# A change to a kernel

A Trainium2 kernel in raw Bass. Each change is traced through the code before it is run; then its result is given, and at the end why.

## The inputs

From the reference program:

~~~python
D_MODEL = 1024
BATCH = 1
SEQ = 1024
DEPTH = 2
N_META = 16
HEAD_DIM = 64
N_HEADS = D_MODEL // HEAD_DIM
N_A_LAYERS = DEPTH // 2
N_B_LAYERS = DEPTH - N_A_LAYERS
DECAY_LORA = 64
ICLR_LORA = 64
VRES_LORA = 32
Q_BLOCK = 128
NORM_EPS = 1e-6
GN_EPS = 64e-5
A_IN_WIDTH = 4 * D_MODEL + DECAY_LORA + ICLR_LORA
kernel_name = "yoco_rwkv7_fox_hybrid"
_drawn_inputs = setup_inputs
def setup_inputs(seed: int = 0) -> dict:
    key = jax.random.key(seed)
    ks = iter(jax.random.split(key, 40))
    D, H, NA, NB = D_MODEL, N_HEADS, N_A_LAYERS, N_B_LAYERS
    def nrm(shape, scale):
        return scale * jax.random.normal(next(ks), shape, jnp.float32)
    def unif(shape):
        return jax.random.uniform(next(ks), shape, jnp.float32, 0.05, 0.95)
    return {
        "x": nrm((BATCH, SEQ, D), 1.0),
        "meta_tokens": nrm((N_META, D), 1.0),
        "a_norm": 1.0 + nrm((NA, D), 0.1),
        "a_w_in": nrm((NA, D, A_IN_WIDTH), D ** -0.5),
        "a_shift_mu": unif((NA, A_IN_WIDTH)),
        "a_vres_down": nrm((NA - 1, D, VRES_LORA), D ** -0.5),
        "a_vres_mu": unif((NA - 1, VRES_LORA)),
        "a_vres_up": nrm((NA - 1, VRES_LORA, D), VRES_LORA ** -0.5),
        "a_vres_bias": 0.5 + nrm((NA - 1, D), 0.1),
        "a_decay_up": nrm((NA, DECAY_LORA, D), 0.5 * DECAY_LORA ** -0.5),
        "a_decay_bias": -0.5 + nrm((NA, D), 0.5),
        "a_iclr_up": nrm((NA, ICLR_LORA, D), ICLR_LORA ** -0.5),
        "a_iclr_bias": nrm((NA, D), 0.1),
        "a_k_k": 0.85 + nrm((NA, D), 0.05),
        "a_k_a": 1.0 + nrm((NA, D), 0.05),
        "a_r_k": nrm((NA, D), 0.1),
        "a_gn_w": 1.0 + nrm((NA, D), 0.1),
        "a_gn_b": nrm((NA, D), 0.02),
        "a_w_out": nrm((NA, D, D), 0.5 * D ** -0.5),
        "kv_norm": 1.0 + nrm((D,), 0.1),
        "kv_w": nrm((D, 2 * D + H), D ** -0.5),
        "kv_f_bias": 3.0 + nrm((H,), 0.5),
        "k_norm": 1.0 + nrm((HEAD_DIM,), 0.1),
        "b_norm": 1.0 + nrm((NB, D), 0.1),
        "b_w_in": nrm((NB, D, 2 * D), D ** -0.5),
        "b_q_norm": 1.0 + nrm((NB, HEAD_DIM), 0.1),
        "b_w_out": nrm((NB, D, D), 0.5 * D ** -0.5),
    }
def setup_inputs(seed=0):
    import zlib
    import numpy as np
    out = dict(_drawn_inputs(seed))
    spreads = {}
    factors = {'meta_tokens': 3.75,
     'a_decay_up': 3.6,
     'a_iclr_bias': 5.31,
     'a_k_k': 8.0,
     'a_k_a': 4.152,
     'a_gn_b': 8.0,
     'kv_norm': 4.775,
     'kv_f_bias': 2.835,
     'k_norm': 8.0,
     'b_norm': 4.862,
     'b_q_norm': 7.581}
    for name, (base, spread) in spreads.items():
        noise = np.random.default_rng([zlib.crc32(name.encode()), seed]).standard_normal(out[name].shape)
        drawn = base * np.exp(spread * noise) if base else spread * noise
        out[name] = __import__('jax').numpy.asarray(drawn.astype(out[name].dtype))
    for name, factor in factors.items():
        out[name] = (out[name] * factor).astype(out[name].dtype)
    return out
~~~

## The kernel

This version passes the check below. Parts that the changes do not touch are left out, as marked.

~~~python
from contextlib import ExitStack
import numpy as np
import concourse.bass as bass
from concourse import mybir
F32 = mybir.dt.float32
F32R = mybir.dt.float32r
BF16 = mybir.dt.bfloat16
ALU = mybir.AluOpType
ACT = mybir.ActivationFunctionType
AX = mybir.AxisListType
P = 128
D = 1024
SEQ = 1024
META = 16
T = SEQ + META
HD = 64
H = D // HD
KO = D // P
SEG = 348
TP = 3 * SEG
CH = 64
NT = 9
# ... lines 23 to 32 left out
SCALE = HD ** -0.5
# ... lines 34 to 41 left out
class Signals:
    def __init__(self, sem):
# ... lines 44 to 54 left out
        self.w_hi = sem("w_hi")
        self.w_half = sem("w_half")
        self.w_lo = sem("w_lo")
# ... lines 58 to 64 stand in the diff
        self.x_evac = sem("x_evac")
        self.xt_stored = sem("xt_stored")
# ... lines 67 to 163 left out
        self.setup_b = sem("setup_b")
        self.setup_bp = sem("setup_bp")
        self.b_done = sem("b_done")
        self.b_evac = sem("b_evac")
# ... lines 168 to 179 left out
        self.m_row_done = sem("m_row_done")
        self.m_row = sem("m_row")
# ... lines 182 to 187 stand in the diff
        self.d_recip = sem("d_recip")
        self.o_scaled = sem("o_scaled")
# ... lines 190 to 199 left out
def build(nc, x, meta, rows, w_in, up, w_out, kv_w, f_bias, b_w_in, b_w_out, ident_d, masks_d, levels_d,
          causal_d, out):
    ctx = ExitStack()
    with ctx:
        def sb(name, shape, dt=F32):
            return ctx.enter_context(nc.sbuf_tensor(name, shape, dt))
        S = Signals(lambda name: ctx.enter_context(nc.semaphore(name)))
# ... lines 207 to 222 left out
        all_ones = sb("all_ones", [P, P])
# ... lines 224 to 228 left out
        pp = sb("pp", [P, NQ])
        cst = sb("cst", [P, 4])
        fb_in = sb("fb_in", [P, 1])
        EPS_RMS, EPS_GN, LN_BACK = (cst[:, i:i + 1] for i in range(3))
        xh = sb("xh", [P, KO, TP], F32R)
        xl = sb("xl", [P, KO, TP], F32R)
        wr = sb("wr", [P, 2, KO, P])
        wh = sb("wh", [P, 4, KO, P], F32R)
        wl = sb("wl", [P, 4, KO, P], F32R)
        gp = sb("gp", [P, 2])
# ... lines 239 to 251 stand in the diff
        at = [0]
        def carve(n):
# ... lines 254 to 256 left out
        def carve_b(n):
            at[0] += n
            assert at[0] <= ARENA_B, at[0]
            return arena_b[:, at[0] - n:at[0]]
        h_t = carve(KO * TP).rearrange("p (k t) -> p k t", k=KO)
# ... lines 262 to 270 left out
        NSEG, SW = len(SEG_T), META + 2 * P
# ... lines 272 to 285 left out
        pm2 = [carve(6 * CH).rearrange("p (x t) -> p x t", x=6) for _ in range(2)]
# ... lines 287 to 292 left out
        mut_lo = carve(TP + 1)
        at[0] = front_at
# ... lines 295 to 303 stand in the diff
        f_in = carve_b(TP)
        at[0] += 2 * NT * P
        f_a, f_b = carve_b(TP), carve_b(TP)
        at[0] = 0
        obq = [carve_b(SEQ), carve_b(SEQ)]
        fin = [carve_b(SEQ), carve_b(SEQ)]
        fo = [carve_b(SEQ).rearrange("p (t c) -> p t c", t=KO) for _ in range(2)]
        hres = [carve_b(SEQ), carve_b(SEQ)]
        G = [ps[:, 0:3, 0:SEG], ps[:, 3:6, 0:SEG]]
# ... lines 313 to 335 left out
        UNITS = [(qb_, kt) for qb_ in range(2) for kt in range(4 * qb_ + 5)]
        NU = len(UNITS)
        def unit(w):
            qb_, kt = UNITS[w]
            q0 = max(qb_ * 512, kt * P - META)
            n_q = qb_ * 512 + 512 - q0
            off = META + q0 - kt * P
            return min(P, T - kt * P), q0, n_q, off, max(0, min(P - off, n_q))
# ... lines 344 to 354 stand in the diff
        def order(e, more):
            maxima = iter([("smax", 1 - e, i) for i in range(NS)])
            def m(n):
                return [next(maxima) for _ in range(n)]
            fill = [[] for _ in GROUPS]
# ... lines 360 to 408 left out
        XT_, X_ = 0, 1
# ... lines 410 to 417 left out
        def head(e):
            return slice(e * HD, (e + 1) * HD)
# ... lines 420 to 506 left out
        def _(sp_):
# ... lines 508 to 582 left out
        def _(pool):
# ... lines 584 to 721 left out
        def _(act):
# ... lines 723 to 790 left out
            def round_act_a(p, s_, steps):
# ... lines 792 to 797 left out
                q_ = p + 1 if s_ == NSEG - 1 else p
# ... lines 799 to 811 left out
                for st_ in steps:
# ... lines 813 to 914 left out
                    elif kind == "mm":
# ... lines 916 to 921 left out
                        act.activation(y_t[:, m0:m0 + 2 * P].rearrange("p (j c t) -> p j c t", j=2, c=2), got[:, :, :, 2, :],
                                       ACT.Copy).then_inc(S.y0_ready, 1)
# ... lines 924 to 929 left out
            act.sem_inc(S.gn_ln, 1)
# ... lines 931 to 962 left out
            split_hi(n % 2, None, 1, n - 1, H)
            split_hi((N_B + 0) % 2, None, 2, N_B - 2)
# ... lines 965 to 971 stand in the diff
                for st_ in steps:
                    kind = st_[0]
# ... lines 974 to 987 stand in the diff
                        n_ = chunk(p, (L_K, L_Q, L_V, L_Z)[j] + i)
                        if i == 0 and j < 3 and half == 0:
                            if first and j == 0:
# ... lines 991 to 995 left out
                        act.wait_ge(S.b_done, n_ + 1)
                        if i == 0 and not first:
                            if j < 2:
# ... lines 999 to 1005 stand in the diff
                            act.wait_ge(S.b_evac, n_ + 1)
                            if j:
                                act.wait_ge(S.b_done, chunk(p, L_SK) + 3)
                            act.activation(bsq, (kb, qb)[j], ACT.Square).then_inc(S.hn_sq, 1)
                    elif kind == "sumsq":
                        j, i = st_[1:]
                        local = (L_SK, L_SQ)[j] + i
                        n_ = chunk(p, local)
# ... lines 1014 to 1028 stand in the diff
                        act.wait_ge(S.f_logit, 1)
                        act.activation(f_a[0:H, :], f_in[0:H, :], ACT.Abs).then_inc(S.f_abs, 1)
                        act.wait_ge(S.f_abs, 1)
                        act.activation(f_a[0:H, :], f_a[0:H, :], ACT.Exp, scale=-1.0).then_inc(S.f_abs, 1)
                        act.wait_ge(S.f_abs, 2)
                        act.activation(f_a[0:H, :], f_a[0:H, :], ACT.Ln, bias=1.0).then_inc(S.f_ln, 1)
                        act.wait_ge(S.c_scaled, 1)
                        act.activation(chi[0:H, :], f_b[0:H, :], ACT.Copy).then_inc(S.c_hi, 1)
                    elif kind == "rsq":
                        j = st_[1]
                        act.wait_ge(S.b_evac, chunk(p, (L_SK, L_SQ)[j]) + 3)
                        act.activation(brs, brs, ACT.Exp, scale=-0.5).then_inc(S.hn_rstd, 1)
# ... lines 1041 to 1046 stand in the diff
                        e = st_[1]
                        q_ = p + 1 - e
                        d = slice(e * HD, (e + 1) * HD)
                        if first:
                            act.wait_ge(S.setup_bp, 8)
                            act.wait_ge(S.c_stored, 32)
                        act.dma_start(f32(kb2[e][HD + 1:HD + 3, :]), c_next[e]).then_inc(C_ROWS[e], 16)
                        act.wait_ge(S.hn_full, 2 * q_ + 1)
                        act.activation(ka[e][d, :], kb[d, :], ACT.Copy).then_inc(S.st_hi, 1)
                    elif kind == "stackq":
                        e = st_[1]
                        q_ = p + 1 - e
                        d = slice(e * HD, (e + 1) * HD)
                        act.wait_ge(S.hn_full, 2 * q_ + 2)
                        act.activation(qa[e][d, :], qb[d, :], ACT.Copy).then_inc(S.st_hi, 1)
                    elif kind == "vrow":
                        e, i = st_[1:]
                        local = (L_VROW0, L_VROW1)[e] + i
# ... lines 1065 to 1078 stand in the diff
                        act.wait_ge(S.b_evac, chunk(p - 1, L_Z) + 3)
                        act.activation(zg, zb, ACT.Tanh, scale=0.5).then_inc(S.bz_tanh, 1)
                    elif kind == "maxrow":
                        e = st_[1]
                        q_ = p + 1 - e
                        for a in range(2):
                            act.wait_ge(S.m_row_done, 4 * q_ + 2 * e + a + 1)
                            act.activation(qb2[e][HD:HD + 1, META + a * 512:META + (a + 1) * 512], ps[0:1, B_SM[a], :],
                                           ACT.Copy, scale=-1.0).then_inc(S.m_row, 1)
                    elif kind == "scores":
                        e, g = st_[1:]
                        for i, w in enumerate(GROUPS[g]):
# ... lines 1091 to 1112 stand in the diff
                more = p < KO - 1
                rows_c = [c_scr[2 * p + 2] if more else None, c_scr[2 * p + 1]]
                round_act(p, order(0, more), rows_c)
                round_act(p, order(1, more), rows_c)
            round_act(KO, [("den", 1)], None)
            split_row(3, KO - 1)
            for m in range(KO):
# ... lines 1120 to 1125 left out
                act.activation(fo[m % 2].rearrange("p (b t) c -> p b (t c)", b=2), ps[:, 4 + 2 * (m % 2):6 + 2 * (m % 2), :],
                               ACT.Copy).then_inc(S.fin_evac, 1)
        @block.vector
        def _(dve):
            def split_lo(slot, n, width=P, raw=None):
                dve.wait_ge(S.w_hi, n + 1)
                dve.tensor_tensor(wl[:, slot, :, 0:width], wr[:, slot if raw is None else raw, :, 0:width],
                                  f32(wh[:, slot, :, 0:width]), ALU.subtract).then_inc(S.w_lo, 1)
# ... lines 1134 to 1166 left out
            dve.memset(all_ones[:, :], 1.0).then_inc(S.setup_dve, 1)
# ... lines 1168 to 1170 left out
            for a in (identc, identf):
                dve.tensor_tensor(a[:, :], ident[:, 0:CH], ident[:, CH:], ALU.add).then_inc(S.setup_dve, 1)
            dve.memset(h_t[:, :, T:TP], 0.0).then_inc(S.x_evac, 1)
            dve.memset(row_stat, 1.0).then_inc(S.x_evac, 1)
            dve.wait_ge(S.param_tr, 1)
            dve.tensor_copy(params[:, 0:ROW_LORA], ps[:, 7, 0:ROW_LORA]).then_inc(S.param_copied, 1)
            dve.tensor_copy(params[:, C_LORA:C_LORA + NROWS - ROW_LORA], ps[:, 7, ROW_LORA:NROWS])\
# ... lines 1178 to 1190 stand in the diff
                dve.wait_ge(S.x_tr, t + 1)
                g, n = 2 * (t % 2), TILE_TOK[t]
# ... lines 1193 to 1221 left out
            dve.memset(reset[0][:, META::CH], 0.0).then_inc(S.setup_dve, 1)
# ... lines 1223 to 1233 left out
            dve.sem_inc(S.gn_scaled, 1)
            dve.sem_inc(S.out_ready, NSEG)
            def split_lo_a(q_, j, half):
                k = slice(4 * half, 4 * half + 4)
                if half:
                    dve.wait_ge(S.w_hi, 4 * q_ + N_A + j + 1)
                else:
                    dve.wait_ge(S.w_half, 4 * q_ + j + 1)
# ... lines 1242 to 1255 left out
            def round_dve_a(p, s_, steps):
# ... lines 1257 to 1261 left out
                q_ = p + 1 if s_ == NSEG - 1 else p
# ... lines 1263 to 1273 left out
                for st_ in steps:
# ... lines 1275 to 1362 left out
                    elif kind == "x" and st_[1]:
# ... lines 1364 to 1372 left out
                        else:
                            dve.tensor_tensor(xs[:, X_, 0, :], got[:, XT_, 0, :], xs[:, XT_, 0, :], ALU.add)
                            for c, hc in enumerate(HALVES):
                                hs = HALVES[1 - c]
                                add = dve.tensor_tensor(xs[hc, X_, 1:nb, :], got[hs, XT_, 1:nb, :], xs[hs, XT_, 1:nb, :],
# ... lines 1378 to 1405 left out
                    elif kind == "y":
# ... lines 1407 to 1409 left out
                        dve.tensor_tensor(y_t[:, m0:m0 + 2 * P], ps[:, B_SY, Y_AT:Y_AT + 2 * P], y_t[:, m0:m0 + 2 * P],
                                          ALU.add).then_inc(S.y_added, 1)
# ... lines 1412 to 1440 left out
            for a in osq:
                dve.memset(a[:, T:TP], 0.0).then_inc(S.setup_dve, 1)
# ... lines 1443 to 1448 left out
            for m in range(KO):
# ... lines 1450 to 1456 left out
                if m:
                    dve.wait_ge(S.h_sq, NT + m + 1)
                    if m > 1:
                        dve.wait_ge(S.h_acc, m - 1)
                    dve.tensor_tensor(rstd, rstd, sq2[m % 2], ALU.add).then_inc(S.h_acc, 1)
            split_lo(N_F % 2, N_F, H)
            split_lo(N_B % 2, N_B)
            normalise()
            dve.wait_ge(S.x_lo, N_XL + 2 * KO)
# ... lines 1466 to 1476 stand in the diff
                    kind = st_[0]
                    if kind == "wsplit":
# ... lines 1479 to 1488 left out
                    elif kind == "forget":
                        dve.wait_ge(S.f_logit, 1)
                        dve.wait_ge(S.f_abs, 1)
                        dve.tensor_scalar(f_in[0:H, :], f_in[0:H, :], 0.0, None, ALU.min).then_inc(S.f_min, 1)
                        dve.wait_ge(S.f_min, 1)
# ... lines 1494 to 1500 stand in the diff
                        dve.wait_ge(S.c_hi, 1)
                        dve.tensor_tensor(clo[0:H, :], f_b[0:H, :], f32(chi[0:H, :]), ALU.subtract).then_inc(S.c_lo, 1)
                        dve.wait_ge(S.c_lo, 1)
                    elif kind == "norm":
                        j = st_[1]
                        dve.wait_ge(S.hn_rstd, 2 * p + 3 + j)
                        dve.scalar_tensor_tensor((kb, qb)[j], (kb, qb)[j], param((C_KN, C_QN)[j]), brs, ALU.mult,
                                                 ALU.mult).then_inc(S.hn_full, 1)
                    elif kind == "stackk":
                        e = st_[1]
                        q_ = p + 1 - e
                        d, o = slice(e * HD, (e + 1) * HD), slice((1 - e) * HD, (2 - e) * HD)
                        dve.wait_ge(S.st_hi, 4 * q_ + 2 * e + 1)
                        dve.tensor_tensor(ka[e][o, :], kb[d, :], f32(ka[e][d, :]), ALU.subtract).then_inc(S.stacked, 1)
                        dve.tensor_copy(kb2[e][0:HD, :], f32(ka[e][d, :])).then_inc(S.stacked, 1)
                    elif kind == "stackq":
                        e = st_[1]
                        q_ = p + 1 - e
                        d, o = slice(e * HD, (e + 1) * HD), slice((1 - e) * HD, (2 - e) * HD)
                        dve.wait_ge(S.st_hi, 4 * q_ + 2 * e + 2)
                        dve.tensor_copy(qc2[e][0:HD, :], f32(qa[e][d, :])).then_inc(S.stacked, 1)
                        dve.tensor_copy(qa[e][o, :], f32(qa[e][d, :])).then_inc(S.stacked, 1)
                        dve.tensor_tensor(qb2[e][0:HD, :], qb[d, :], f32(qa[e][d, :]), ALU.subtract)\
                            .then_inc(S.stacked, 1)
                    elif kind == "gate":
                        dve.wait_ge(S.bz_tanh, p + 1)
                        dve.scalar_tensor_tensor(zg, zg, 1.0, zb, ALU.add, ALU.mult).then_inc(S.bz_gate, 1)
                    elif kind == "smax":
# ... lines 1529 to 1534 left out
                        if i == NS - 1:
                            dve.wait_ge(S.smax, base + NS)
                            dve.tensor_reduce(mcol, mpart.rearrange("p (t i) -> p t i", i=3), AX.X, ALU.max)\
                                .then_inc(S.mcol_ready, 1)
# ... lines 1539 to 1552 stand in the diff
                        if n_ >= 0:
                            dve.wait_ge(S.d_recip, n_ + 1)
                            dve.wait_ge(S.pv_free, 2 * n_ + 2)
                            dve.scalar_tensor_tensor(ob[b, :], ob[b, :], 0.5, den[b, :], ALU.mult, ALU.mult)\
                                .then_inc(S.o_scaled, 1)
                            dve.wait_ge(S.o_scaled, n_ + 1)
                            dve.wait_ge(S.bz_gate, q_ + 1)
                            dve.tensor_tensor(ob[b, :], ob[b, :], zg[b, META:T], ALU.mult).then_inc(S.o_gated, 1)
# ... lines 1561 to 1567 left out
            for m in range(KO):
# ... lines 1569 to 1573 left out
                dve.tensor_tensor(fin[m % 2], ps[:, g:g + 2, :].rearrange("p b c -> p (b c)"), hres[m % 2],
                                  ALU.add).then_inc(S.fin_sum, 1)
# ... lines 1576 to 1578 left out
        def _(pe):
            def products(group, slot, width=P, segs=3, seg=SEG, channels=range(KO)):
                for c in range(segs):
                    acc = group[0:width, c, 0:seg]
# ... lines 1583 to 1595 left out
            def spread(c):
                a, b = PARTS_X[c]
                pe.wait_ge(S.x_diag, 4 if c == 0 else NT)
                for t in range(a, b):
                    n, t0 = TILE_TOK[t], TILE_AT[t] - TILE_AT[a]
                    mm = pe.matmul(ps[:, 4 + c, t0:t0 + n], all_ones[0:n, :], diag[t][0:n, 0:n], start=True, stop=True,
                                   skip_group_check=True)
# ... lines 1603 to 1631 left out
            def round_pe_a(p, s_, steps):
# ... lines 1633 to 1640 left out
                q_ = p + 1 if s_ == NSEG - 1 else p
# ... lines 1642 to 1689 left out
                def p_seed(nb):
                    pe.matmul(ps[:, B_P, 0:nb * CH], identb[:, :],
                              identc[:, :].unsqueeze(1).to_broadcast([P, nb, CH]), start=True, stop=False,
                              skip_group_check=True)
# ... lines 1694 to 1701 left out
                def xt_block(l, block):
# ... lines 1703 to 1705 left out
                    for c, hc in enumerate(HALVES):
                        r = far(x, c)
                        if l:
                            mm = pe.matmul(x_banks[r, xt_cols(nb, x)], pm[r, x, :], xs[r, XT_, x, :], start=True, stop=True,
                                           skip_group_check=True)
                        else:
                            mm = pe.matmul(x_banks[r, p_cols(x)], xs[hc, X_, x, :], ident[hc, hc], start=True, stop=True,
                                           skip_group_check=True)
# ... lines 1714 to 1728 left out
                def wu_block(block):
                    x, j, e = block
                    xs, rows_l = xs2[late[1] % 2], rows2[late[1] % 2]
                    for hc in HALVES:
# ... lines 1733 to 1736 left out
                        else:
                            mm = pe.matmul(ps[hc, B_R[1], x * P:(x + 1) * P], xs[hc, X_, x, :],
                                           rows_l[hc, j, R_A:R_Q + 1:R_Q, head(e)], start=True, stop=True,
                                           skip_group_check=True)
                    return mm
                merged = has_early and has_late
                for st_ in steps:
# ... lines 1744 to 1783 left out
                    elif kind == "amat":
# ... lines 1785 to 1793 left out
                        for a, src in enumerate((b_t, k_t)):
                            for i, (j, u) in enumerate(these):
                                for c, hc in enumerate(HALVES):
                                    l0, c0 = local_cols(u).start + c * CH, u * P + c * CH
                                    o = slice((4 * i + 2 * a) * CH, (4 * i + 2 * a + 2) * CH)
                                    for e in range(2):
                                        mm = pe.matmul(ps[hc, B_M[e], o], src[head(e), l0:l0 + CH],
                                                       ar[head(e), :, c0:c0 + CH], start=True, stop=True,
                                                       skip_group_check=True)
                        mm.then_inc(S.a_done, 1)
                    elif kind == "tr":
# ... lines 1805 to 1810 left out
                        for i, (j, u) in enumerate(these):
# ... lines 1812 to 1816 left out
                            pe.matmul(ps[:, B_R[i], R_V * P:(R_V + 1) * P], v_t[:, lc], centre, start=True, stop=True,
                                      skip_group_check=True).then_inc(S.tr_done, 1)
# ... lines 1819 to 1916 left out
                    elif kind == "mm":
# ... lines 1918 to 1924 left out
                        if su == 0:
                            h1 = HALVES[1]
                            for e in range(2):
# ... lines 1928 to 1930 left out
                                for a, pairs in enumerate((y0, n_0)):
                                    o = slice(META_AT + a * CH, META_AT + (a + 1) * CH)
                                    for i, (lhs, rhs) in enumerate(pairs):
                                        pe.matmul(ps[head(e), B_P, o], lhs, rhs, start=(i == 0), stop=(i == 1),
                                                  skip_group_check=True)
# ... lines 1936 to 2025 left out
            over(G[0], all_ones[:, :], rstd).then_inc(S.h_sumsq, 1)
            pe.wait_ge(S.w_lo, N_B + 2)
            pe.wait_ge(S.h_ln, 3)
            for k in range(KO):
# ... lines 2030 to 2033 left out
                for i in range(3):
# ... lines 2035 to 2037 left out
                    mm = pe.matmul(G[0][:, i, :], wh[:, N_B % 2, k, :], xl[:, k, t], start=False, stop=(k == KO - 1))
                    if k == KO - 1:
                        mm.then_inc(S.b_done, 1)
            def round_pe(p, steps):
                first = p < 0
                for st_ in steps:
                    kind = st_[0]
                    if first and st_[0:2] == ("proj", 0):
                        continue
# ... lines 2047 to 2053 stand in the diff
                        slot = (N_B + j) % 2
                        if i == 0 and st_[3] == 0:
                            pe.wait_ge(S.w_lo, 4 * p + 4 + N_B + j + 2)
                        t = slice(i * SEG, (i + 1) * SEG)
                        half = st_[3]
                        for k in range(4 * half, 4 * half + 4):
                            pe.matmul(bank[:, 0:SEG], wh[:, slot, k, :], xh[:, k, t], start=(k == 0), stop=False)
                            pe.matmul(bank[:, 0:SEG], wl[:, slot, k, :], xh[:, k, t], start=False, stop=False)
                            mm = pe.matmul(bank[:, 0:SEG], wh[:, slot, k, :], xl[:, k, t], start=False,
                                           stop=(k == KO - 1))
                        if half:
                            mm.then_inc(S.b_done, 1)
                    elif kind == "sumsq":
                        if i == 0:
# ... lines 2068 to 2073 stand in the diff
                            pe.wait_ge(S.b_evac, chunk(p - j, L_V) + 3)
                        pe.sem_inc(S.begun, 1)
                        for t in range(7) if i == 0 else range(7, NT):
                            n_k, c0 = min(P, T - t * P), (t - 7 * i) * HD
                            mm = pe.transpose(bank[0:n_k, c0:c0 + HD], vb[d, t * P:t * P + n_k], ident[d, d])
                        mm.then_inc(S.b_done, 1)
                    elif kind == "smax":
                        e, i = st_[1:]
                        q_ = p + 1 - e
                        base = NS * (2 * q_ + e)
                        t, _, k0, k1 = KSEG[i]
                        bank = ps[:, B_SM[i % 2], :]
                        if i == 0:
                            pe.wait_ge(S.stacked, 10 * q_ + 5 * e + 3)
                            pe.wait_ge(C_ROWS[e], 16 * q_ + 16)
                            if not first:
                                pe.wait_ge(S.m_row, 4 * q_ + 2 * e)
# ... lines 2091 to 2108 left out
                    elif kind == "scores":
# ... lines 2110 to 2114 left out
                        if n0:
                            pe.wait_ge(S.p_exp, n0)
                        for i, w in enumerate(GROUPS[g]):
                            n_k, q0, n_q, off, n_diag = unit(w)
                            kt = UNITS[w][1]
                            o = ps[0:n_k, B_ST[i], 0:n_q]
                            ks, qs_ = slice(kt * P, kt * P + n_k), slice(META + q0, META + q0 + n_q)
                            pe.matmul(o, ka[e][:, ks], qa[e][:, qs_], start=True, stop=False, skip_group_check=True)
                            mm = pe.matmul(o, kb2[e][0:HD + 3, ks], qb2[e][0:HD + 3, qs_], start=False,
                                           stop=(n_diag == 0), skip_group_check=True)
                            if n_diag:
                                mm = pe.matmul(ps[0:n_k, B_ST[i], 0:n_diag], identb[:, 0:n_k],
                                               causal[:, off:off + n_diag], start=False, stop=True, skip_group_check=True)
# ... lines 2128 to 2150 stand in the diff
                pe.wait_ge(S.fin_sum, m + 1)
                if m >= 2:
# ... lines 2153 to 2213 left out
~~~

## The check

Each version is built for the chip and then run in the instruction-level simulator with its race detector on. The run must end, and the outputs must be finite and agree with the reference within bounds. A version can fail by a data race, a semaphore race, a deadlock, NaN or inf, wrong values, a read of memory that it has not written, or a refusal by the build. The simulator fills memory that was never written with NaN and refuses most reads of bytes that still belong to an earlier tile.

## Change 1, to the kernel above

~~~diff
--- before.py
+++ after.py
@@ -58,7 +58,6 @@
         self.proj_done = sem("proj_done")
         self.param_tr = sem("param_tr")
         self.param_copied = sem("param_copied")
-        self.param_derived = sem("param_derived")
         self.setup_dve = sem("setup_dve")
         self.setup_pool = sem("setup_pool")
         self.x_tr = sem("x_tr")
@@ -182,6 +181,7 @@
         self.st_done = sem("st_done")
         self.p_exp = sem("p_exp")
         self.pv_done = sem("pv_done")
+        self.exp_added = sem("exp_added")
         self.pv_read = sem("pv_read")
         self.pv_free = sem("pv_free")
         self.d_ln = sem("d_ln")
@@ -239,13 +239,13 @@
         ARENA = 24288
         with nc.sbuf_tensor("arena", [P, ARENA], F32) as arena:
             pass
-        ka = [sb(f"ka{e}", [P, TP], F32R) for e in range(2)]
-        qa = [sb(f"qa{e}", [P, TP], F32R) for e in range(2)]
+        ka, qa = ([sb(f"{n_}0", [P, TP], F32R), a[:, 2:4, :, :].rearrange("p s k c -> p (s k c)")[:, 0:TP]]
+                  for n_, a in (("ka", wh), ("qa", wl)))
         kb2 = [sb(f"kb2{e}", [P, TP], F32R) for e in range(2)]
         qb2 = [sb(f"qb2{e}", [P, TP], F32R) for e in range(2)]
         qc2 = [sb(f"qc2{e}", [P, TP], F32R) for e in range(2)]
         EXTRA = slice(HD, HD + 3)
-        ARENA_B = 13848
+        ARENA_B = 15160
         arena_b = sb("arena_b", [P, ARENA_B])
         chi, clo = (a[:, 2:4, :, :].rearrange("p s k c -> p (s k c)")[:, 0:TP] for a in (wh, wl))
         ps = ctx.enter_context(nc.psum_tensor("ps", [P, 8, 512], F32))
@@ -295,9 +295,11 @@
         osq = [carve(TP), carve(TP)]
         at[0] = 0
         kb, qb, zb, vb, bsq, brs, zg = (carve_b(TP) for _ in range(7))
-        vflat = [carve_b(NT * P).rearrange("p (t x) -> p t x", t=NT) for _ in range(2)]
+        vflat = [carve_b(NT * HD).rearrange("p (t x) -> p t x", t=NT) for _ in range(2)]
         pt = [carve_b(512) for _ in range(4)]
         ob, den = carve_b(SEQ), carve_b(SEQ)
+        acc = [[carve_b(512) for _ in range(2)] for _ in range(2)]
+        other = carve_b(512)
         mcol = carve_b(KO)
         mpart = carve_b(3 * KO)
         at[0] = 6 * TP
@@ -344,11 +346,21 @@
         KSEG = [(t, i, 512 * i, min(512 * i + 512, META + (t + 1) * P)) for t in range(KO)
                 for i in range(-(-(META + (t + 1) * P) // 512))]
         NS = len(KSEG)
-        L_VROW1, L_K, L_SK, L_Q, L_SQ, L_V, L_VROW0, L_Z = 0, 2, 5, 8, 11, 14, 17, 19
-        NCH = 22
+        L_VROW1, L_K, L_SK, L_DEN1, L_Q, L_SQ, L_DEN0, L_V, L_VROW0, L_Z = 0, 2, 5, 8, 9, 12, 15, 16, 19, 21
+        NCH, NCH_0 = 24, 20
         B_G, B_SM, B_ST, B_PV = (0, 1), (2, 3), (4, 5), (6, 7)
         def chunk(p, local):
-            return NCH * p + NCH - 2 + local
+            if p < 0:
+                return local - 2 - (local > L_DEN1) - (local > L_DEN0)
+            return NCH_0 + NCH * p + local
+        def den_chunk(p, e):
+            if p >= KO - 1:
+                return chunk(KO - 1, 4 if p == KO else 3 - e)
+            return chunk(p, L_DEN1 if e else L_DEN0)
+        ADDS = [w for w in range(NU) if UNITS[w][1]]
+        NADD = len(ADDS)
+        def side(e, i):
+            return slice((e + i) % 2 * HD, (e + i) % 2 * HD + HD)
         GROUPS = [(0, 1), (2, 3), (4,), (5, 6), (7, 8), (9, 10), (11, 12), (13,)]
         def proj(j, i, *between):
             return [("proj", j, i, 0), *between, ("proj", j, i, 1)]
@@ -965,7 +977,7 @@
             normalise()
             def split_b(p, j):
                 act.wait_ge(S.w_scaled, 4 * p + 6 + j)
-                act.wait_ge(S.b_done, NCH * p + (15, 20, 25, 31)[j])
+                act.wait_ge(S.b_done, (chunk(p - 1, L_V), chunk(p - 1, L_Z), chunk(p, L_K), chunk(p, L_Q))[j] + 3)
                 act.activation(wh[:, (N_B + j) % 2, :, :], wr[:, (N_B + j) % 2, :, :], ACT.Copy).then_inc(S.w_hi, 1)
             def round_act(p, steps, c_next):
                 first = p < 0
@@ -974,14 +986,14 @@
                     if kind == "wsplit":
                         if p == KO - 1:
                             act.wait_ge(W_LOADED[(N_BO + 1) % 2], 16 * ((N_BO + 1) // 2 + 1))
-                            act.wait_ge(S.b_done, NCH * KO - 2)
+                            act.wait_ge(S.b_done, chunk(KO - 1, 0))
                             act.activation(wh[:, (N_BO + 1) % 2, :, :], wr[:, (N_BO + 1) % 2, :, :], ACT.Copy)\
                                 .then_inc(S.w_hi, 1)
                         else:
                             split_b(p + 1, 0)
                     elif kind == "orow":
                         if st_[1] == 0:
-                            act.wait_ge(S.b_done, NCH * KO - 2)
+                            act.wait_ge(S.b_done, chunk(KO - 1, 0))
                         split_row(3, st_[1])
                     elif kind == "proj":
                         j, i, half = st_[1:]
@@ -999,7 +1011,7 @@
                                 act.wait_ge(S.stacked, 10 * p + (6, 10)[j])
                             elif j == 3:
                                 act.wait_ge(S.bz_gate, p + 1)
-                        bank = i if first and j == 0 else B_G[(i + (L_K, L_Q, L_V, L_Z)[j]) % 2]
+                        bank = i if first and j == 0 else B_G[n_ % 2]
                         act.activation((kb, qb, vb, zb)[j][:, i * SEG:(i + 1) * SEG], ps[:, bank, 0:SEG],
                                        ACT.Copy).then_inc(S.b_evac, 1)
                         if i == 2 and j < 2:
@@ -1014,15 +1026,23 @@
                         act.wait_ge(S.b_done, n_ + 1)
                         if i == 0 and not (first and j == 0):
                             act.wait_ge(S.hn_full, 2 * p + 2 + j)
-                        act.activation(brs[:, i * SEG:(i + 1) * SEG], ps[:, B_G[local % 2], 0:SEG], ACT.Ln,
+                        act.activation(brs[:, i * SEG:(i + 1) * SEG], ps[:, B_G[n_ % 2], 0:SEG], ACT.Ln,
                                        scale=1.0 / HD, bias=EPS_RMS).then_inc(S.b_evac, 1)
                     elif kind == "den":
                         n_ = 2 * (p - st_[1]) + st_[1]
-                        if n_ >= 0:
-                            act.wait_ge(S.pv_read, 2 * n_ + 2)
-                            act.activation(den[head(st_[1]), :], den[head(st_[1]), :], ACT.Ln).then_inc(S.d_ln, 1)
+                        ch = den_chunk(p, st_[1])
+                        act.wait_ge(S.b_done, ch + 1)
+                        if n_ < 0:
+                            act.sem_inc(S.b_evac, 1)
+                        else:
+                            if n_ >= 2:
+                                act.wait_ge(S.o_scaled, n_ - 1)
+                            bank = ps[:, B_ST[0] if p == KO else B_G[ch % 2], :]
+                            act.activation(den[head(st_[1]), 0:512], bank[0:HD, :], ACT.Ln).then_inc(S.d_ln, 1)
+                            act.activation(den[head(st_[1]), 512:], bank[HD:, :], ACT.Ln).then_inc(S.b_evac, 1)
                             if ("rsq", 1 - st_[1]) not in steps:
                                 act.wait_ge(S.d_ln, n_ + 1)
+                                act.wait_ge(S.b_evac, ch + 1)
                                 act.activation(den[head(st_[1]), :], den[head(st_[1]), :], ACT.Exp, scale=-1.0)\
                                     .then_inc(S.d_recip, 1)
                     elif kind == "forget":
@@ -1041,6 +1061,7 @@
                         n_ = 2 * p - 1 + j
                         if ("den", 1 - j) in steps and n_ >= 0:
                             act.wait_ge(S.d_ln, n_ + 1)
+                            act.wait_ge(S.b_evac, den_chunk(p, 1 - j) + 1)
                             act.activation(den[head(1 - j), :], den[head(1 - j), :], ACT.Exp, scale=-1.0)\
                                 .then_inc(S.d_recip, 1)
                     elif kind == "stackk":
@@ -1065,14 +1086,13 @@
                         act.wait_ge(S.b_done, chunk(p, local) + 1)
                         if p + e > 0:
                             act.wait_ge(S.pv_done, NU * (2 * p + 1 - e))
-                        c = slice(e * HD, (e + 1) * HD)
-                        bank = ps[:, B_G[local % 2], :]
+                        bank = ps[:, B_G[chunk(p, local) % 2], :]
                         if i == 0:
-                            act.activation(vflat[e][:, 0:7, c], bank[:, 0:7 * HD].rearrange("p (t c) -> p t c", c=HD),
+                            act.activation(vflat[e][:, 0:7, :], bank[:, 0:7 * HD].rearrange("p (t c) -> p t c", c=HD),
                                            ACT.Copy).then_inc(S.b_evac, 1)
                         else:
-                            act.activation(vflat[e][:, 7, c], bank[:, 0:HD], ACT.Copy)
-                            act.activation(vflat[e][0:META, 8, c], bank[0:META, HD:2 * HD], ACT.Copy)\
+                            act.activation(vflat[e][:, 7, :], bank[:, 0:HD], ACT.Copy)
+                            act.activation(vflat[e][0:META, 8, :], bank[0:META, HD:2 * HD], ACT.Copy)\
                                 .then_inc(S.b_evac, 1)
                     elif kind == "gate":
                         act.wait_ge(S.o_gated, 2 * p + 1)
@@ -1091,22 +1111,26 @@
                             n_k, q0, n_q, _, _ = unit(w)
                             n_ = NU * (2 * p + e) + w
                             act.wait_ge(S.st_done, n_ + 1)
+                            qb_, kt = UNITS[w]
                             if n_ >= 4:
                                 act.wait_ge(S.pv_done, n_ - 3)
-                            act.activation(pt[n_ % 4][0:n_k, 0:n_q], ps[0:n_k, B_ST[i], 0:n_q], ACT.Exp,
-                                           scale=SCALE).then_inc(S.p_exp, 1)
+                                if UNITS[(n_ - 4) % NU][1]:
+                                    act.wait_ge(S.exp_added, NADD * ((n_ - 4) // NU) + ADDS.index((n_ - 4) % NU) + 1)
+                            if kt == 0 and p:
+                                act.wait_ge(S.b_done, den_chunk(p - 1 + e, e) + 1)
+                            act.activation((pt[n_ % 4] if kt else acc[e][qb_])[0:n_k, 0:n_q], ps[0:n_k, B_ST[i], 0:n_q],
+                                           ACT.Exp, scale=SCALE).then_inc(S.p_exp, 1)
                     elif kind == "weighted":
                         e, g = st_[1:]
                         w = GROUPS[g][-1]
                         qb_, kt = UNITS[w]
                         if kt == 4 * qb_ + 4:
-                            b, o = slice(e * HD, (e + 1) * HD), slice((1 - e) * HD, (2 - e) * HD)
-                            c = slice(qb_ * 512, (qb_ + 1) * 512)
-                            if qb_ == 0:
-                                if p:
-                                    act.wait_ge(S.o_scaled, 2 * p + e - 1)
+                            c = slice(0 if qb_ else unit(1)[1], 512)
+                            if 2 * p + e:
+                                act.wait_ge(S.pv_free, 2 * (2 * p + e) + qb_)
                             act.wait_ge(S.pv_done, NU * (2 * p + e) + w + 1)
-                            act.activation(den[b, c], ps[o, B_PV[qb_], :], ACT.Copy).then_inc(S.pv_read, 1)
+                            act.activation(other[side(e, 0), c], ps[side(e, 1), B_PV[qb_], c], ACT.Copy)\
+                                .then_inc(S.pv_read, 1)
             round_act(-1, first_round(), [c_scr[0], None])
             split_b(0, 0)
             for p in range(KO):
@@ -1178,13 +1202,13 @@
                 .then_inc(S.param_copied, 1)
             dve.wait_ge(S.param_copied, 2)
             dve.tensor_scalar(param(Q_NR * KO, 4 * KO), param(Q_MUR * KO, 4 * KO), -1.0, 1.0, ALU.mult, ALU.add)\
-                .then_inc(S.param_derived, 1)
+                .then_inc(S.param_copied, 1)
             dve.tensor_scalar(param(Q_HDB * KO, 2 * KO), param(Q_DB * KO, 2 * KO), 0.5, None, ALU.mult)\
-                .then_inc(S.param_derived, 1)
+                .then_inc(S.param_copied, 1)
             dve.tensor_scalar(param(Q_NKA * KO, KO), param(Q_KA * KO, KO), -1.0, 1.0, ALU.mult, ALU.add)\
-                .then_inc(S.param_derived, 1)
+                .then_inc(S.param_copied, 1)
             dve.tensor_scalar(param(C_NLORA), param(C_LORA), -1.0, 1.0, ALU.mult, ALU.add)\
-                .then_inc(S.param_derived, 1)
+                .then_inc(S.param_copied, 1)
             dve.memset(f32(wl[:, 1, 0, 0:1]), 0.0).then_inc(S.w_lo, 1)
             dve.wait_ge(S.w_lo, 1)
             for t in range(NT):
@@ -1466,11 +1490,9 @@
             dve.wait_ge(S.proj_done, AFTER_A + N_F + 1)
             g = G[N_F % 2]
             dve.tensor_scalar(seg3(f_in[0:H, :]), g[0:H], fb_in[0:H, :], None, ALU.add).then_inc(S.f_logit, 1)
-            dve.memset(vflat[0][:, :, HD:], 1.0).then_inc(S.setup_b, 1)
-            dve.memset(vflat[1][:, :, 0:HD], 1.0).then_inc(S.setup_b, 1)
             dve.memset(f_b[0:H, :], 1.0).then_inc(S.setup_b, 1)
             dve.memset(mpart, MASKED).then_inc(S.setup_b, 1)
-            dve.wait_ge(S.setup_b, 4)
+            dve.wait_ge(S.setup_b, 2)
             dve.sem_inc(S.o_gated, 1)
             def round_dve(p, steps):
                 for st_ in steps:
@@ -1494,7 +1516,7 @@
                         dve.wait_ge(S.f_ln, 1)
                         dve.tensor_tensor(f_in[0:H, :], f_in[0:H, :], f_a[0:H, :], ALU.subtract).then_inc(S.f_log, 1)
                         dve.wait_ge(S.f_log, 1)
-                        dve.wait_ge(S.setup_b, 3)
+                        dve.wait_ge(S.setup_b, 1)
                         dve.tensor_tensor_scan(f_a[0:H, :], f_b[0:H, :], f_in[0:H, :], 0.0, ALU.mult, ALU.add).then_inc(S.f_cum, 1)
                         dve.wait_ge(S.f_cum, 1)
                         dve.tensor_scalar(f_b[0:H, :], f_a[0:H, :], -1.0 / SCALE, None, ALU.mult).then_inc(S.c_scaled, 1)
@@ -1539,14 +1561,28 @@
                             dve.wait_ge(S.mcol_ready, 2 * (p + 1 - e) + e + 1)
                     elif kind == "weighted":
                         e, g = st_[1:]
+                        for w in GROUPS[g]:
+                            qb_, kt = UNITS[w]
+                            if kt:
+                                n_k, q0, n_q, _, _ = unit(w)
+                                n_ = NU * (2 * p + e) + w
+                                a = acc[e][qb_][0:n_k, q0 - 512 * qb_:512]
+                                dve.wait_ge(S.p_exp, n_ + 1)
+                                dve.wait_ge(S.pv_done, NU * (2 * p + e) + (w - kt) + 1)
+                                if kt > 1:
+                                    dve.wait_ge(S.exp_added, NADD * (2 * p + e) + ADDS.index(w))
+                                dve.tensor_tensor(a, a, pt[n_ % 4][0:n_k, 0:n_q], ALU.add).then_inc(S.exp_added, 1)
                         w = GROUPS[g][-1]
                         qb_, kt = UNITS[w]
                         if kt == 4 * qb_ + 4:
-                            b, c = head(e), slice(qb_ * 512, (qb_ + 1) * 512)
+                            b, lone = head(e), 0 if qb_ else unit(1)[1]
                             if qb_ == 0:
                                 dve.wait_ge(S.ob_free, max(2 * p + e, 1))
-                            dve.wait_ge(S.pv_done, NU * (2 * p + e) + w + 1)
-                            dve.tensor_copy(ob[b, c], ps[b, B_PV[qb_], :]).then_inc(S.pv_free, 1)
+                            dve.wait_ge(S.pv_read, 2 * (2 * p + e) + qb_ + 1)
+                            if lone:
+                                dve.tensor_copy(ob[b, 0:lone], ps[b, B_PV[qb_], 0:lone])
+                            dve.tensor_tensor(ob[b, 512 * qb_ + lone:512 * qb_ + 512], ps[b, B_PV[qb_], lone:],
+                                              other[b, lone:], ALU.add).then_inc(S.pv_free, 1)
                     elif kind == "gated":
                         b, q_ = head(st_[1]), p - st_[1]
                         n_ = 2 * q_ + st_[1]
@@ -2047,7 +2083,7 @@
                     if kind in ("proj", "sumsq", "vrow"):
                         j, i = st_[1:3]
                         local = {"proj": (L_K, L_Q, L_V, L_Z), "sumsq": (L_SK, L_SQ), "vrow": (L_VROW0, L_VROW1)}[kind][j] + i
-                        bank = ps[:, B_G[local % 2], :]
+                        bank = ps[:, B_G[chunk(p, local) % 2], :]
                         if st_[3:] != (1,):
                             pe.wait_ge(S.b_evac, chunk(p, local) - 1)
                     if kind == "proj":
@@ -2068,6 +2104,21 @@
                             pe.wait_ge(S.hn_sq, 2 * p + 3 + j)
                         pe.matmul(bank[:, 0:SEG], head_ones[:, :], bsq[:, i * SEG:(i + 1) * SEG], start=True, stop=True)\
                             .then_inc(S.b_done, 1)
+                    elif kind == "den":
+                        e, q_ = st_[1], p - st_[1]
+                        ch = den_chunk(p, e)
+                        if q_ < 0:
+                            pe.sem_inc(S.b_done, 1)
+                        else:
+                            bank = ps[:, B_ST[0] if p == KO else B_G[ch % 2], :]
+                            pe.wait_ge(S.exp_added, NADD * (2 * q_ + e + 1))
+                            pe.wait_ge(S.b_evac, ch - 1)
+                            if p == KO:
+                                pe.wait_ge(S.p_exp, 2 * NU * KO)
+                            for a in range(2):
+                                mm = pe.matmul(bank[a * HD:(a + 1) * HD, :], all_ones[:, 0:HD], acc[e][a], start=True,
+                                               stop=True, skip_group_check=True)
+                            mm.then_inc(S.b_done, 1)
                     elif kind == "vrow":
                         d = slice(j * HD, (j + 1) * HD)
                         if i == 0:
@@ -2128,23 +2179,25 @@
                             mm.then_inc(S.st_done, 1)
                     elif kind == "weighted":
                         e, g = st_[1:]
-                        for w in GROUPS[g]:
+                        for i, w in enumerate(GROUPS[g]):
                             qb_, kt = UNITS[w]
                             n_k, q0, n_q, _, _ = unit(w)
                             n_ = NU * (2 * p + e) + w
-                            pe.wait_ge(S.p_exp, n_ + 1)
+                            if i == 0:
+                                pe.wait_ge(S.p_exp, n_ + len(GROUPS[g]))
                             if w == 0:
                                 pe.wait_ge(S.b_evac, chunk(p - 1 + e, (L_VROW0, L_VROW1)[e]) + 2)
                             if kt == 0 and 2 * p + e:
                                 for sem in (S.pv_free, S.pv_read):
                                     pe.wait_ge(sem, 2 * (2 * p + e) + qb_ - 1)
-                            pe.matmul(ps[:, B_PV[qb_], q0 - 512 * qb_:512], vflat[e][0:n_k, kt, :],
-                                      pt[n_ % 4][0:n_k, 0:n_q], start=(kt == 0), stop=(kt == 4 * qb_ + 4),
-                                      skip_group_check=True).then_inc(S.pv_done, 1)
+                            pe.matmul(ps[side(e, i), B_PV[qb_], q0 - 512 * qb_:512], vflat[e][0:n_k, kt, :],
+                                      pt[n_ % 4][0:n_k, 0:n_q] if kt else acc[e][qb_], start=(kt <= 1),
+                                      stop=(kt >= 4 * qb_ + 3), skip_group_check=True).then_inc(S.pv_done, 1)
             round_pe(-1, first_round())
             for p in range(KO):
                 round_pe(p, order(0, p < KO - 1))
                 round_pe(p, order(1, p < KO - 1))
+            round_pe(KO, [("den", 1)])
             for sem in (S.pv_free, S.pv_read):
                 pe.wait_ge(sem, 4 * KO)
             def back(m):
~~~

### Trace

**1. Hunks.**
- `param_derived` is dropped; its four increments move to `param_copied`. `exp_added` is new.
- `ka[1]`, `qa[1]` become views of `wh`/`wl` slots 2:4. `ARENA_B` is 15160.
- `vflat` is halved; `acc` (2x2x512) and `other` (512) are added.
- Chunk numbers gain two denominator chunks; `split_b`, `wsplit`, `orow` and the bank choices follow.
- ACT `den` reads a PSUM bank; `scores` writes kt 0 into `acc`; `weighted` copies one half into `other`.
- DVE drops two memsets, adds `pt` into `acc`, and sums `ps` with `other`.
- PE gains `den`, and splits PV into two 64-partition halves.

**2. Arena sums.** In `arena_b`: seven TP end at 7308, `vflat` 8460, `pt` 10508, `ob`/`den` 12556, `acc` 14604, `other` 15116, `mcol` 15124, `mpart` 15148. That is below 15160. Outside it stand eight TP tensors, 8352, so the total is 23512 against ARENA 24288. The space shrinks.

**3. Moved addresses.** `arena_b` now starts at least 8352 words past the start of the old arena, so it lies behind `h_t` (8·1044). `f_in` is written after `proj_done` for N_F, a projection over normalised x, and `kb` after a full projection, so the reads of `h_t` in `normalise` are behind both. `qc2` now lies inside the `h_t` range, where `kb2` and `qb2` lay before; the setup lines that may touch it are left out. `f_a` (9612..10656) now covers `pt[2]`, `pt[3]` and some of `ob`; `f_b` covers `ob` and `den`. `pt` and `den` are first written by ACT after `act.wait_ge(S.c_stored, 32)`, and `ob` by DVE downstream of that. Forget data is finished by then.

**4. `ka[1]` over `chi`, `qa[1]` over `clo`.** Could head 1 overwrite `chi` before its DMA? ACT's first-round `stackk` waits `c_stored` 32, and its `e=1` copies come in round 0. DVE writes the other half only after `st_hi`. B weights use slots `(N_B + j) % 2`, that is 0 and 1. Both halves of 64 partitions are written over all of TP, so nothing is read stale.

**5. Chunk counts.** Round -1: K gives 0..2, SK 3..5, Q 6..8, SQ 9..11, V 12..14, VROW0 15..16, Z 17..19; 20 chunks equal `NCH_0`. Round p: VROW1 0,1; K 2..4; SK 5..7; DEN1 8; Q 9..11; SQ 12..14; DEN0 15; V 16..18; VROW0 19,20; Z 21..23; total 24. For `split_b` the old numbers 22p+15, +20, +25, +31 equal the new expressions under the old constants. The old `NCH * KO - 2` is `chunk(KO - 1, 0)`. In the last round VROW1 takes 0,1 and the dens 2, 3, then 4 in round KO. The position of `den` in `order` is left out; the test on `("rsq", 1 - st_[1])` agrees with DEN1 by SK and DEN0 by SQ.

**6. Empty den at p=0.** Chunk 28 is `pe.sem_inc(S.b_done, 1)` and `act.sem_inc(S.b_evac, 1)`. Can these run ahead of chunk 27's matmul or evacuation? The Trainium skill's PSUM page says a sequencer-only increment is no completion signal. On that reading `b_evac` could reach 28 with chunk 27 still in flight, and PE's chunk 29, on the same bank, waits for exactly 28. ACT first waits `b_done` 29, which does not cover its own activation. Whether `sem_inc` is sequencer-only in the simulator is not shown; all increments of each semaphore come from one engine in program order. This stays an open risk, not a certain fault.

**7. PV halves.** Units with qb 0: kt 0, 2, 4 go to `side(e, 0)`, kt 1 and 3 to `side(e, 1)`, because the groups are (0,1),(2,3),(4). kt 1 has q0 = 112, so side 1 holds columns 112:512. For qb 1, groups (5,6)...(13) give even kt side 0 and odd kt side 1, and kt 1 has q0 = 512, the whole bank. `start=(kt <= 1)` clears bits per bank and quadrant, so the two 64-partition halves do not disturb each other (the PSUM page). Stops fall on kt 3,4 and 7,8. `lone` is 112 or 0, and DVE copies 0:112 alone. No unwritten column is read.

**8. `other`.** One buffer serves every drain. ACT writes head(e) partitions from the far half after `pv_done`; DVE waits `pv_read` 2n+qb+1. ACT's next write waits `pv_free` 2n+qb, every earlier sum. For n=0, qb=1 that is 1: right. DVE's sum has one PSUM and one SBUF input on the same start partition, which is legal. PE reuses bank qb after both counters reach 2n+qb-1, the previous head's drain.

**9. `acc`.** kt 0 writes all [128, 512], so the denominator matmul reads nothing unwritten. Does an add change `acc` while PV kt 0 reads it? DVE waits `pv_done` to base+(w-kt)+1, which includes that matmul. Adds are chained: for w=2, `ADDS.index(2)`=1, the add of w=1; for w=13, 11. At w=6, kt 1, no chain is needed, as ACT wrote the buffer and `p_exp` covers it. Refill at p≥1 waits `b_done` of `den_chunk(p-1+e, e)`: head 0 reads DEN0 of round p-1, head 1 DEN1 of round p, both the preceding use.

**10. `pt` reuse.** Unit n waits `pv_done` n-3 and, where n-4 was an add, its count. At n=14, n-4=10 gives 0+ADDS.index(10)+1 = 9 (w 1,2,3,4,6,7,8,9,10). Right. n=4 skips, since unit 0 went to `acc`. The add sits in the same `weighted` step as the PV matmul already awaited, and DVE's waits ahead of it in that step are on scores and matmuls of that group or an earlier one and on its own earlier adds, so no cycle shows.

**11. Denominator.** PE waits `exp_added` 12(2q+e+1) and `b_evac` ch-1, then writes two column halves, M=64, K=128, N=512. ACT reads them with shifted partitions into `den[head]`, after `o_scaled` n-1, which frees head n-2. Exp waits both `d_ln` n+1 and `b_evac` ch+1, so both Ln halves are covered. For p=KO bank 4 is used after `p_exp` 2·14·8 = 224; the last score tile has been read. Output transposes into bank 4 follow `fin_sum`, which needs this result.

**12. Values.** Units with kt 1 and up add only their columns q0 onward; key partitions beyond n_k (kt 8: 16) are left alone. The ones matmul sums the 128 partitions, equal to the old ones columns of `vflat`.

**13. Small counts.** `setup_b` now has two memsets here: f_b first (wait 1), mpart second (wait 2). `param_copied` 3..6 come after the wait for 2, so a wait for 2 cannot be met by them. No printed line waits on `param_derived`.

**14. Weighing.** No printed line forces a failure. The riskiest new access is the in-place add into `acc` beside PV's read, closed by `dve.wait_ge(S.pv_done, NU * (2 * p + e) + (w - kt) + 1)`. The remaining doubts are the bare increments of step 6, which would show as a race, and the hidden `order` and setup lines. The forecast is a pass.

Verdict before the run: it passes the check (chance of passing: 70 in 100).

### Result

The version failed with a semaphore race.

~~~text
SemaphoreRace: PE (I-26037) increments semaphore 221:b_done from 28 to 29 and is not ordered after Activation (I-3820)'s wait for it >= 27, which can be met by PE (I-26034) (incremented it to 27) and also by this update: on hardware the wait may pass after either.
~~~

## Trying a fix

Step 6 is the fault: I-26037 is the bare `pe.sem_inc(S.b_done, 1)` of empty chunk 28 (28 to 29). I-26034 ends chunk 26, the 27 that ACT awaits. PE must first see `b_evac` at 28; this also orders `act.sem_inc(S.b_evac, 1)`, the same slip.

~~~diff
--- before.py
+++ after.py
@@ -2109,4 +2109,5 @@
                         ch = den_chunk(p, e)
                         if q_ < 0:
+                            pe.wait_ge(S.b_evac, ch)
                             pe.sem_inc(S.b_done, 1)
                         else:
~~~

`b_evac` at 28 means chunk 27 is evacuated, after ACT's waits for 27 and 28, so the bare increment can meet neither. ACT's own bare increment follows its wait for 29, hence PE's wait. No count changes. PE now stops slightly earlier than chunk 29's identical wait, and a cycle is unlikely if the hidden `order` keeps SK before DEN1. The larger risk is a second fault in the moved buffers, which this one hid. Chance of passing: 77 in 100.

The patched version passed the check.

The pass confirms the cause and bears out the guess about the left-out `order`, that no cycle forms. The patch is a cure: 27 alone would leave chunk 27's matmul uncovered, while `b_evac` 28 covers it and, through ACT's wait for 29, ACT's bare increment too. It gives up any overlap of PE work between this `den` step and chunk 29 with chunk 27's evacuation. The patched version was not run on a chip.

## Why change 1 failed

The deciding rule is on the Trainium skill's PSUM page: semaphore operations are sequencer instructions, which wait only for earlier instructions to be dispatched.

Before the change, the printed increments of `b_done` hung on PE's own matmuls and transposes, and `den` raised no chunk counter, so no printed bare increment of a chunk counter could run ahead. A chip can be harmed: ACT may read the bank while PE still writes it (not run).

The trace in hindsight. Step 6 stood at the right line and let it go. It leaned on "all increments of each semaphore come from one engine in program order", although issue order is not completion order. It had the PSUM page's rule and doubted only whether the simulator treats `sem_inc` so; the message shows that the detector does not order it behind the matmuls.

It followed `b_evac` and did not work out what had completed when `b_done` was raised. The empty branch has no wait at all. Chunk 27's wait, PE's highest printed one on `b_evac` before it, asks for 26, which vouches only up to chunk 25; set against ACT's wait for 27, that shows the window. The real branch's `pe.wait_ge(S.b_evac, ch - 1)`, which is 27, would still have left chunk 27's matmul open.

Its second suspicion, ACT's `act.sem_inc(S.b_evac, 1)` running ahead of chunk 27's evacuation, rests on the same rule. No run shows it by itself; the patched version keeps that line and orders it through PE's new wait. Step 14 then forecast a pass over an open risk.

Step 8 holds a false sentence that did not cause the failure: "For n=0, qb=1 that is 1: right". The guard `if 2 * p + e:` skips that wait for n=0. What the printed lines offer instead is unit 13's wait for the `exp_added` count of unit 9, an add that DVE issues after its first sum if the left-out `order` keeps the groups in turn.

To carry over. Where a skipped stage is replaced by a bare `sem_inc` on a counter that work still in flight also raises, check that it is ordered after each wait for a lower count, or after the increments that such a wait counts, and see which waits the empty branch lost with the work.
